# Router logits as four column-tiled partial products with a recombining matmul, plus reordered second norm and PE filler work

A Trainium2 kernel in raw Bass, reviewed for correctness before it was run.

## The reference

~~~python
import math
import jax, jax.numpy as jnp
from jax import lax
import numpy as np
D_MODEL = 1024
BATCH = 1
SEQ = 512
DEPTH = 1
N_Q_HEADS = 8
N_KV_HEADS = 2
HEAD_DIM = 64
ATTN_WIDTH = N_Q_HEADS * HEAD_DIM
WINDOW = 128
BLOCK = 128
CONV_WIDTH = D_MODEL - ATTN_WIDTH
CONV_K = 3
QKV_COLS = (N_Q_HEADS + 2 * N_KV_HEADS) * HEAD_DIM
IN_COLS = QKV_COLS + 3 * CONV_WIDTH
N_EXPERTS = 32
TOP_K = 4
D_FF = D_MODEL
SWIGLU_ALPHA = 1.702
SWIGLU_LIMIT = 7.0
MOE_BLOCK = 128
EPS = 1e-5
kernel_name = "hymba_conv_swa_sink_alibi_moe"
def rmsnorm(x, g):
    x32 = x.astype(jnp.float32)
    y = x32 * lax.rsqrt(jnp.mean(x32 * x32, axis=-1, keepdims=True) + EPS)
    return (y * g.astype(jnp.float32)).astype(x.dtype)
def alibi_slopes(n_heads):
    return jnp.exp2(-8.0 * jnp.arange(1, n_heads + 1, dtype=jnp.float32) / n_heads)
def sliding_window_attention(q, k, v, sinks):
    bsz, s_len = q.shape[0], q.shape[1]
    nb = s_len // BLOCK
    grp = N_Q_HEADS // N_KV_HEADS
    qb = q.reshape(bsz, nb, BLOCK, N_KV_HEADS, grp, HEAD_DIM)
    kb = k.reshape(bsz, nb, BLOCK, N_KV_HEADS, HEAD_DIM)
    vb = v.reshape(bsz, nb, BLOCK, N_KV_HEADS, HEAD_DIM)
    def band(t):
        prev = jnp.concatenate([jnp.zeros_like(t[:, :1]), t[:, :-1]], axis=1)
        return jnp.concatenate([prev, t], axis=2)
    kband, vband = band(kb), band(vb)
    scale = 1.0 / math.sqrt(HEAD_DIM)
    s = jnp.einsum('bnqhgd,bnshd->bnhgqs', qb, kband,
                   preferred_element_type=jnp.float32) * scale
    qi = jnp.arange(BLOCK)[:, None]
    kj = jnp.arange(2 * BLOCK)[None, :]
    dist = qi + BLOCK - kj
    kpos = jnp.arange(nb)[:, None, None] * BLOCK + kj[None] - BLOCK
    valid = (dist >= 0) & (dist < WINDOW) & (kpos >= 0)
    slopes = alibi_slopes(N_Q_HEADS).reshape(N_KV_HEADS, grp)
    s = s - slopes[:, :, None, None] * dist.astype(jnp.float32)
    s = jnp.where(valid[None, :, None, None], s, -jnp.inf)
    sink = sinks.astype(jnp.float32).reshape(N_KV_HEADS, grp)[None, None, :, :, None, None]
    sink = jnp.broadcast_to(sink, s.shape[:-1] + (1,))
    p = jax.nn.softmax(jnp.concatenate([s, sink], axis=-1), axis=-1)[..., :-1]
    o = jnp.einsum('bnhgqs,bnshd->bnqhgd', p.astype(v.dtype), vband)
    return o.reshape(bsz, s_len, ATTN_WIDTH)
def short_conv(b_gate, c_gate, x_in, conv_w):
    u = c_gate * x_in
    s_len = u.shape[1]
    u_pad = jnp.pad(u, ((0, 0), (CONV_K - 1, 0), (0, 0)))
    y = (conv_w[0] * u_pad[:, 0:s_len]
         + conv_w[1] * u_pad[:, 1:s_len + 1]
         + conv_w[2] * u_pad[:, 2:s_len + 2])
    return b_gate * y
def clamped_swiglu(hu):
    x_glu, x_lin = hu[..., :D_FF], hu[..., D_FF:]
    x_glu = jnp.minimum(x_glu, SWIGLU_LIMIT)
    x_lin = jnp.clip(x_lin, -SWIGLU_LIMIT, SWIGLU_LIMIT)
    return x_glu * jax.nn.sigmoid(SWIGLU_ALPHA * x_glu) * (x_lin + 1.0)
def moe(h, w_router, b_router, w1, b1, w2, b2):
    bsz, s_len, d = h.shape
    n_tok = bsz * s_len
    xt = h.reshape(n_tok, d)
    logits = (xt @ w_router + b_router).astype(jnp.float32)
    top_val, top_idx = lax.top_k(logits, TOP_K)
    gates = jax.nn.softmax(top_val, axis=-1).astype(h.dtype)
    nk = n_tok * TOP_K
    e_flat = top_idx.reshape(nk)
    tok_flat = jnp.arange(nk, dtype=jnp.int32) // TOP_K
    g_flat = gates.reshape(nk)
    order = jnp.argsort(e_flat)
    e_sorted, tok_sorted, g_sorted = e_flat[order], tok_flat[order], g_flat[order]
    counts = jnp.bincount(e_flat, length=N_EXPERTS)
    padded = (counts + MOE_BLOCK - 1) // MOE_BLOCK * MOE_BLOCK
    starts = jnp.cumsum(counts) - counts
    pstarts = jnp.cumsum(padded) - padded
    pends = pstarts + padded
    dest = pstarts[e_sorted] + (jnp.arange(nk, dtype=jnp.int32) - starts[e_sorted])
    n_rows = (nk + MOE_BLOCK - 1) // MOE_BLOCK * MOE_BLOCK + N_EXPERTS * MOE_BLOCK
    n_blocks = n_rows // MOE_BLOCK
    row_tok = jnp.full((n_rows,), n_tok, jnp.int32).at[dest].set(tok_sorted)
    row_gate = jnp.zeros((n_rows,), h.dtype).at[dest].set(g_sorted)
    blk_start = jnp.arange(n_blocks, dtype=jnp.int32) * MOE_BLOCK
    blk_expert = jnp.minimum(jnp.searchsorted(pends, blk_start, side='right'), N_EXPERTS - 1)
    x_pad = jnp.concatenate([xt, jnp.zeros((1, d), xt.dtype)], axis=0)
    x_rows = x_pad[row_tok].reshape(n_blocks, MOE_BLOCK, d)
    def expert_block(args):
        xb, e = args
        act = clamped_swiglu(xb @ w1[e] + b1[e])
        return act @ w2[e] + b2[e]
    y_rows = lax.map(expert_block, (x_rows, blk_expert)).reshape(n_rows, d)
    out = jax.ops.segment_sum(y_rows * row_gate[:, None], row_tok, num_segments=n_tok + 1)[:n_tok]
    return out.reshape(bsz, s_len, d)
def setup_inputs(seed: int = 0) -> dict:
    key = jax.random.key(seed)
    ks = jax.random.split(key, 16)
    f32 = jnp.float32
    nrm = lambda k, shape, scale: jax.random.normal(k, shape, f32) * scale
    return {
        'x': nrm(ks[0], (BATCH, SEQ, D_MODEL), 1.0),
        'g_mix': 1.0 + nrm(ks[1], (DEPTH, D_MODEL), 0.02),
        'w_in': nrm(ks[2], (DEPTH, D_MODEL, IN_COLS), D_MODEL ** -0.5),
        'conv_w': nrm(ks[3], (DEPTH, CONV_K, CONV_WIDTH), CONV_K ** -0.5),
        'sinks': nrm(ks[4], (DEPTH, N_Q_HEADS), 0.5),
        'g_attn_out': 1.0 + nrm(ks[5], (DEPTH, ATTN_WIDTH), 0.02),
        'g_conv_out': 1.0 + nrm(ks[6], (DEPTH, CONV_WIDTH), 0.02),
        'w_out': nrm(ks[7], (DEPTH, D_MODEL, D_MODEL), D_MODEL ** -0.5),
        'g_ffn': 1.0 + nrm(ks[8], (DEPTH, D_MODEL), 0.02),
        'w_router': nrm(ks[9], (DEPTH, D_MODEL, N_EXPERTS), D_MODEL ** -0.5),
        'b_router': nrm(ks[10], (DEPTH, N_EXPERTS), 0.01),
        'w1': nrm(ks[11], (DEPTH, N_EXPERTS, D_MODEL, 2 * D_FF), D_MODEL ** -0.5),
        'b1': nrm(ks[12], (DEPTH, N_EXPERTS, 2 * D_FF), 0.02),
        'w2': nrm(ks[13], (DEPTH, N_EXPERTS, D_FF, D_MODEL), D_FF ** -0.5),
        'b2': nrm(ks[14], (DEPTH, N_EXPERTS, D_MODEL), 0.02),
        'g_final': 1.0 + nrm(ks[15], (D_MODEL,), 0.02),
    }
def reference(x, g_mix, w_in, conv_w, sinks, g_attn_out, g_conv_out, w_out,
              g_ffn, w_router, b_router, w1, b1, w2, b2, g_final):
    bsz, s_len, _ = x.shape
    split_at = [ATTN_WIDTH, ATTN_WIDTH + N_KV_HEADS * HEAD_DIM, QKV_COLS,
                QKV_COLS + CONV_WIDTH, QKV_COLS + 2 * CONV_WIDTH]
    for l in range(DEPTH):
        h = rmsnorm(x, g_mix[l])
        p = h @ w_in[l]
        q, k, v, b_gate, c_gate, x_in = jnp.split(p, split_at, axis=-1)
        q = q.reshape(bsz, s_len, N_Q_HEADS, HEAD_DIM)
        k = k.reshape(bsz, s_len, N_KV_HEADS, HEAD_DIM)
        v = v.reshape(bsz, s_len, N_KV_HEADS, HEAD_DIM)
        attn = sliding_window_attention(q, k, v, sinks[l])
        conv = short_conv(b_gate, c_gate, x_in, conv_w[l])
        mix = jnp.concatenate([rmsnorm(attn, g_attn_out[l]),
                               rmsnorm(conv, g_conv_out[l])], axis=-1)
        x = x + mix @ w_out[l]
        h = rmsnorm(x, g_ffn[l])
        x = x + moe(h, w_router[l], b_router[l], w1[l], b1[l], w2[l], b2[l])
    return rmsnorm(x, g_final)
_drawn_inputs = setup_inputs
def setup_inputs(seed=0):
    import zlib
    import numpy as np
    out = dict(_drawn_inputs(seed))
    spreads = {}
    factors = {'b1': 6.77, 'b2': 7.859, 'g_final': 2.865}
    for name, (base, spread) in spreads.items():
        noise = np.random.default_rng([zlib.crc32(name.encode()), seed]).standard_normal(out[name].shape)
        drawn = base * np.exp(spread * noise) if base else spread * noise
        out[name] = __import__('jax').numpy.asarray(drawn.astype(out[name].dtype))
    for name, factor in factors.items():
        out[name] = (out[name] * factor).astype(out[name].dtype)
    return out
~~~

## The kernel before

This version passed the check below.

Parts that the change does not touch are left out, as marked.

~~~python
from contextlib import ExitStack
import concourse.bass as bass
from concourse import mybir
F32 = mybir.dt.float32
F32R = mybir.dt.float32r
BF16 = mybir.dt.bfloat16
I32 = mybir.dt.int32
U32 = mybir.dt.uint32
ALU = mybir.AluOpType
ACT = mybir.ActivationFunctionType
AX_X = mybir.AxisListType.X
P = 128
D = 1024
SEQ = 512
TB = SEQ // P
KT = D // P
HEADS, KV_HEADS, HD = 8, 2, 64
GRP = HEADS // KV_HEADS
AW = HEADS * HD
CW = D - AW
CT = CW // P
CONV_K = 3
QKV = (HEADS + 2 * KV_HEADS) * HD
CONV_COLS = 3 * CW
QKV_TILES = QKV // P
E = 32
TOPK = 4
FF = 1024
SLOT = 2 * FF
W2_SLOTS = 4
W2_K = KT // W2_SLOTS
PER = KT + W2_SLOTS
RING = 20
RING_B = 4
RING_C = 2
FINAL_AT = PER
DMA_SCRATCH = 4096
ROWS_AT = 4
USES = 6
ALPHA = 1.702
LIMIT = 7.0
EPS = 1e-5
NEG = -1e30
UNUSED = 1 << 20
ROWS = SEQ * TOPK
LIST_BLOCKS = SEQ // P
LIST_RANKS = SEQ + P
MAX_OVERFLOW = 32
OVF_ROWS = MAX_OVERFLOW
KINDS = "BBSS" + "BBSBSBS" * 4
BIG = [kind == "B" for kind in KINDS]
N_BIG = sum(BIG)
HALF = P // 2
QUARTER = P // 4
MANY = HALF + QUARTER
PART = MANY * KT
HALVES, QUARTERS = range(2)
GROUP = 4
STATIC = 2
PICKED = 3
PICK_BANKS = (6, 3)
OVF_W = 4
TURNS = (0, 2, 1, 3)
W_OUT_LATE = (3, 4, 5)
W_OUT_EARLY = tuple(c for c in range(KT) if c not in W_OUT_LATE)
W_OUT_ORDER = (0, 1, 2, 3, 6, 7, 4, 5)
W_OUT_PLACES = (6, 7, 4, 5, 0, 1, 2, 3)
LOGIT_BANKS = (6, 0)
TURN_BANKS = (4, 4, 4, 2)
def head_place(h):
    return (h % 2) * (HEADS // 2) + h // 2
def place_head(at):
    return (at % (HEADS // 2)) * 2 + at // (HEADS // 2)
def layer_kernel(nc, x, g_mix, w_in, conv_w, sinks, g_attn_out, g_conv_out, w_out,
                 g_ffn, w_router, b_router, w1, b1, w2, b2, g_final, out):
    ctx = ExitStack()
    with ctx:
        def sb(name, shape, dt=F32):
            return ctx.enter_context(nc.sbuf_tensor(name, shape, dt))
        def sb_r(name, shape, offset, dt=F32R):
            return nc.alloc_sbuf_tensor_at(name, shape, dt, offset=offset)
        def sem(name):
            return ctx.enter_context(nc.semaphore(name))
        h2_dram = nc.dram_tensor("h2_rows", (SEQ, D), F32).ap()
        list_dram = nc.dram_tensor("slot_list", (LIST_RANKS * E, 2), I32).ap()
        y_dram = nc.dram_tensor("expert_rows", (ROWS, D), F32).ap()
        ovf_dram = nc.dram_tensor("overflow_table", (OVF_ROWS, OVF_W), I32).ap()
        X = sb("X", [P, TB, D])
# ... lines 89 to 118 left out
        ring_b = sb_r("ring_b", [P, RING_B, SLOT], nc.sbuf_base - 3 * SLOT * 4, F32)
        early = sb("early", [P, 4 * SEQ + CONV_K - 1])
        bias_split = sb("bias_split", [3 * E, 2 * FF + D], BF16)
        expert_sel = sb("expert_sel", [3 * E, E], BF16)
        bias_sel = sb("bias_sel", [3 * E, 2, P], BF16)
        ident = sb("ident", [P, P])
        earlier = sb("earlier", [P, P], BF16)
        ones_bf = sb("ones_bf", [P, P], BF16)
        ones_col = sb("ones_col", [P, 1])
        upto = sb("upto", [E, E], BF16)
        ident_bf = sb("ident_bf", [E, 3, E], BF16)
        iota_e = sb("iota_e", [P, E])
        iota_o = sb("iota_o", [OVF_ROWS, 1])
        eps_col = sb("eps_col", [P, 1])
        table_use = sb("table_use", [P, 1])
        w_rt = sb("w_rt", [P, KT, E])
        b_rt = sb("b_rt", [P, E])
        gain_col = sb("gain_col", [P, KT])
        gain_chunk = sb("gain_chunk", [P, KT])
# ... lines 138 to 180 left out
        ps = ctx.enter_context(nc.psum_tensor("ps", [P, 8, 512], F32))
# ... lines 182 to 195 left out
        bias_raw = ring1[0:3 * E, spare + HEADS * 2 * P:spare + HEADS * 2 * P + 2 * FF]
        w_qkv_sb = ring2[:, 0:KT * QKV].rearrange("p (k c) -> p k c", k=KT)
        w_out_sb = ring2[:, :].rearrange("p (c j n) -> p c j n", c=KT, j=2)
        w_out_lo = ring2_r[:, :].rearrange("p (c j n) -> p c j n", c=KT, j=2)
        w_out_hi = ring1_r[:, KT // 2 * SLOT:].rearrange("p (c j n) -> p c j n", c=KT, j=2)
        def first_pick(t):
            if t < 2:
                return slots[:, :, :, :].rearrange("p b e w -> p (b e w)").bitcast(F32)[:, t * MANY:(t + 1) * MANY]
            return w_rt[:, :, :].rearrange("p k e -> p (k e)")[:, (t - 2) * MANY:(t - 1) * MANY]
        cur_token = slots[:, LIST_BLOCKS, 0:2, 0:1]
        list_fill = slots[:, :, :, :].rearrange("p b e w -> p (b e w)")
        conv_sq = normed[:, :, :].rearrange("p a (c t) -> p (a c) t", c=2)
        qT = mixer[:, 0:4 * SEQ].rearrange("p (a t) -> p a t", a=HEADS // 2)
        convT = mixer[:, 4 * SEQ:8 * SEQ].rearrange("p (c t) -> p c t", c=CT)
        kT = mixer[:, 8 * SEQ:10 * SEQ].rearrange("p (g t) -> p g t", g=KV_HEADS)
        v_sb = mixer[:, 10 * SEQ:11 * SEQ].rearrange("p (t d) -> p t d", t=TB)
        c_gate = mixer[:, 11 * SEQ:12 * SEQ]
        attnT = qT
        mixT_hi = xnT_hi
# ... lines 215 to 239 left out
        X_SUM, X_STD, X_R, A_STD, C_STD, H_SUM, H_STD, H_R, F_SUM, F_STD, F_R = range(0, 11 * TB, TB)
        def width(view, big):
            return view[:, 0:HALF * KT + (QUARTER * KT if big else 0)]
        B_GLU, B_BOTH, B_LIN, B_Y, B_T = 0, 1, 2, 4, 6
# ... lines 244 to 260 left out
        convy_ready, sq_ready, convT_ready = sem("convy_ready"), sem("sq_ready"), sem("convT_ready")
        probs_turned, pT_act, pT_dve = sem("probs_turned"), sem("pT_act"), sem("pT_dve")
        vT_ready, vT_turned, probs_ready = sem("vT_ready"), sem("vT_turned"), sem("probs_ready")
        pv_done, osq_ready, o_ready, osqs_ready, csqs_ready = sem("pv_done"), sem("osq_ready"), sem("o_ready"), sem("osqs_ready"), sem("csqs_ready")
        sums_done, gstd_ready = sem("sums_done"), sem("gstd_ready")
        wout_hi, wout_lo, mix_hi, mix_lo = sem("wout_hi"), sem("wout_lo"), sem("mix_hi"), sem("mix_lo")
        oproj_done, x2_half, std2_ready, h2_ready = sem("oproj_done"), sem("x2_half"), sem("std2_ready"), sem("h2_ready")
        h2_turned, h2_stored, tokens_ready = sem("h2_turned"), sem("h2_stored"), sem("tokens_ready")
        h2T_a, h2T_b = sem("h2T_a"), sem("h2T_b")
        logits_done, wrt_ready, negtop_ready, gexp_ready = sem("logits_done"), sem("wrt_ready"), sem("negtop_ready"), sem("gexp_ready")
        chosen_ready, rank_done, entries_ready = sem("chosen_ready"), sem("rank_done"), sem("entries_ready")
        first_pick_ready = sem("first_pick_ready")
        pick_ready, tok_summed, sort_ready, order_done, order_ready = sem("pick_ready"), sem("tok_summed"), sem("sort_ready"), sem("order_done"), sem("order_ready")
        counts_done, nb_ready, prefix_done, ovf_ready, ovf_in = sem("counts_done"), sem("nb_ready"), sem("prefix_done"), sem("ovf_ready"), sem("ovf_in")
        list_written, slots_in, tok_ready = sem("list_written"), sem("slots_in"), sem("tok_ready")
        slots_ready, sel_ready = sem("slots_ready"), sem("sel_ready")
        cur_copied, cur_ready = sem("cur_copied"), sem("cur_ready")
        rows_in, rows_cleared = sem("rows_in"), sem("rows_cleared")
        rows_turned, rows_ready = sem("rows_turned"), sem("rows_ready")
# ... lines 280 to 330 left out
        def _(sp):
            with nc.allow_non_contiguous_dma(reason="small parameter columns"):
# ... lines 333 to 353 left out
                sp.dma_start(gain_ffn[:, :], g_ffn[0].partition_broadcast(P)).then_inc(small_in, 16)
                sp.dma_start(w_rt[:, :, :], w_router[0].rearrange("(k p) e -> p k e", p=P)).then_inc(small_in, 16)
                sp.dma_start(b_rt[:, :], b_router[0].partition_broadcast(P)).then_inc(small_in, 16)
                sp.dma_start(gain_col[:, :], g_ffn[0].rearrange("(k p) -> p k", p=P)).then_inc(small_in, 16)
# ... lines 358 to 363 left out
            def load_w2(e, k, r):
                src = w2[0, e].rearrange("(s p j) n -> p s (j n)", p=P, j=2 * W2_K)
                sp.dma_start(ring(r, 2).rearrange("p j n -> p (j n)"), src[:, k // 2, :]).then_inc(slot_in[r], 16)
            def load_first(*slots):
                for n in slots:
                    e, k = divmod(n, KT)
# ... lines 370 to 444 left out
        def _(pe):
# ... lines 446 to 588 left out
            def out_first():
# ... lines 590 to 597 left out
                high_low(1)
            def out_proj(t, n, amid=None):
                if n == 0:
                    pe.wait_ge(mix_lo, t + 1)
# ... lines 602 to 620 left out
            def turn_h2(t):
                pe.wait_ge(x2_half, TB + t + 1)
                if t == 0:
                    pe.wait_ge(gstd_ready, 1)
                elif t < TB - 1:
                    pe.wait_ge(h2T_a, t)
                    pe.wait_ge(h2T_b, t)
                turn_rows(X[:, t, :], TURN_BANKS[t]).then_inc(h2_turned, 1)
            def keep_busy(count):
                for _ in range(count):
                    mm(ps[:, 1, :], bias_sel[:, 0, :], bias_split[:, 0:512], start=True, stop=True)
            def router(t):
                pe.wait_ge(h2T_a, t + 1)
                pe.wait_ge(h2T_b, t + 1)
                if t == 0:
                    pe.wait_ge(wrt_ready, 1)
                elif t == 1:
                    pe.wait_ge(x2_half, 2 * TB - 1)
                else:
                    pe.wait_ge(chosen_ready, t - 1)
                logits = ps[:, LOGIT_BANKS[t % 2], 0:E]
                for k in range(KT):
                    ins = mm(logits, xnT[:, k, t * P:(t + 1) * P], w_rt[:, k, :],
                             start=(k == 0), stop=(k == KT - 1))
                ins.then_inc(logits_done, 1)
            def rank(t):
                pe.wait_ge(chosen_ready, t + 1)
                if t == 0:
                    pe.wait_ge(consts_ready, 2)
                if t == 2:
                    pe.wait_ge(pick_ready, t)
                own = ps[:, 7, t * E:(t + 1) * E]
                ins = mm(own, earlier[:, :], chosen[:, t, :], start=True, stop=(t == 0))
                if t:
# ... lines 655 to 668 left out
            attend(TB - 1)
            out_first()
            out_proj(2, 0)
            out_proj(3, 0)
            out_proj(0, 1)
            out_proj(1, 1)
            turn_h2(0)
            out_proj(2, 1, lambda: router(0))
            turn_h2(1)
            out_proj(3, 1, lambda: router(1))
            turn_h2(2)
            rank(0)
            rank(1)
            turn_h2(3)
            router(2)
            router(3)
            def pick_rows(t, chunks=range(KT)):
                pe.wait_ge(first_pick_ready, t + 1)
                for k in chunks:
                    by_chunk = X[:, t, :].rearrange("p (s q j) -> p s j q", j=2, q=P)
                    ins = mm(ps[:, PICK_BANKS[k // 4], k % 4 * MANY:(k % 4 + 1) * MANY], by_chunk[:, k // 2, k % 2, :], first_pick(t),
                             start=(t == 0 and k % 4 == 0), stop=(t == TB - 1 and k % 4 == 3))
                return ins
            pe.wait_ge(negtop_ready, 3)
            pick_rows(0)
            rank(2)
            pick_rows(1)
            rank(3)
            pe.wait_ge(biases_ready, 2)
            pe.wait_ge(cur_ready, 2)
            keep_busy(1)
            pick_rows(2)
            pick_rows(3).then_inc(rows_turned, 1)
            pe.wait_ge(pick_ready, TB)
            for t in range(TB):
                for part in range(2):
                    ins = mm(ps[:, 5, 1:2], pick[:, 1, t, :], tok_value[:, t, part:part + 1],
                             start=(t == 0 and part == 0), stop=(t == TB - 1 and part == 1))
            ins.then_inc(tok_summed, 1)
            mm(ps[0:E, 4, 0:1], chosen_cum[:, TB, :], ones_bf[:, 0:1], start=True, stop=True)
            mm(ps[0:E, 4, E:2 * E], ones_bf[:, 0:E], chosen_cum[:, TB, :], start=True, stop=True).then_inc(counts_done, 1)
            pe.wait_ge(biases_ready, 2)
            pe.wait_ge(cur_ready, 1)
            w1_bias(BIG[0], 0)
            def order_sums():
                pe.wait_ge(sort_ready, 1)
                mm(ps[0:1, 5, 2 * E:3 * E], expert_no[:, :], in_place[:, :], start=True, stop=True)
                mm(ps[0:3 * E, 5, 3 * E:4 * E], ident_bf[:, :, :].rearrange("e s f -> e (s f)"), in_place[:, :], start=True, stop=True)
                mm(ps[:, 5, 4 * E:6 * E], ones_bf[0:E, :], diag[:, :, :].rearrange("e s f -> e (s f)"), start=True, stop=True).then_inc(order_done, 1)
            def overflow_sums():
                pe.wait_ge(nb_ready, 1)
                mm(ps[0:OVF_ROWS, 4, 6 * E:7 * E], ovf_nb16[:, :], upto[:, :], start=True, stop=True)
# ... lines 721 to 744 left out
            def turn_act_of(i):
# ... lines 746 to 750 left out
                turn(act_v, BIG[i], act_turned)
            def w1_product(big, parity, slot, x_of, amid={}):
                for k0 in range(0, KT, GROUP):
                    for k in range(k0, k0 + GROUP):
# ... lines 755 to 764 left out
                    for k in range(k0, k0 + GROUP if big else k0):
                        w = ring(slot(k)[0])[:, 0, :]
                        for q in range(4):
                            mm(ps[q * QUARTER:(q + 1) * QUARTER, B_BOTH, :], x_of(k)[1], quarter_cols(w, q),
                               start=False, stop=(k == KT - 1), tile_position=(0, q * QUARTER)).then_inc(slot_used, 1 + q // 2)
            def w2_product(big, parity, slot, bank):
                for half in range(2):
                    mm(ps[half * HALF:(half + 1) * HALF, bank, :], bias_sel[:, parity, half * HALF:(half + 1) * HALF],
                       bias_split[:, 2 * FF + half * 512:2 * FF + (half + 1) * 512], start=True, stop=False).then_inc(w2_begun, 1 if big else 3)
                for q in range(4 if big else 0):
                    mm(ps[q * QUARTER:(q + 1) * QUARTER, bank + 1, 0:256], bias_sel[:, parity, q * QUARTER:(q + 1) * QUARTER],
                       bias_split[:, 2 * FF + q * 256:2 * FF + (q + 1) * 256], start=True, stop=False,
                       tile_position=(0, q * QUARTER)).then_inc(w2_begun, 1)
                steps = [(s, j) for s in range(W2_SLOTS) for j in range(W2_K)]
                for at in range(0, len(steps), GROUP):
# ... lines 780 to 788 left out
                    for s, j in steps[at:at + GROUP if big else at]:
                        for q in range(4):
# ... lines 791 to 793 left out
                            if j == W2_K - 1:
                                ins.then_inc(slot_used, 1 + q // 2)
            def third_sums():
                pe.wait_ge(pick_ready, 2 * TB)
                for t in range(TB):
# ... lines 799 to 802 left out
            def first_product(i, parity):
                if i:
                    pe.wait_ge(cur_ready, i + 1)
                    pe.wait_ge(glu_ready, i)
                    pe.wait_ge(lin_ready, i)
                    w1_bias(BIG[i], parity)
                pe.wait_ge(rows_ready, 2 * (i + 1))
                amid = {}
                if i == 0:
                    amid = {1: order_sums, 3: overflow_sums, GROUP: third_sums}
                elif i == 1:
                    amid = {GROUP: lambda: turn_act_of(0)}
                w1_product(BIG[i], parity, lambda k: (w1_slot(i, k) % RING, *arrived[w1_slot(i, k)]),
                           x_of_lines if i < PICKED else x_of_parts,
                           amid)
            def second_product(i, parity, bank):
                pe.wait_ge(actT_ready, 2 * (i + 1))
                w2_product(BIG[i], parity, lambda k: (w2_slot(i, k) % RING, *arrived[w2_slot(i, k)]), bank)
            def compute(i, parity):
# ... lines 822 to 834 left out
            def overflow(o, i):
# ... lines 836 to 839 left out
                pe.wait_ge(rows_ready, i * 2 + 2)
                pe.wait_ge(cur_ready, i + 1)
                def slot(c):
                    return c, slot_in[spare_slot(c)], (o + 1) * 16 + landed[spare_slot(c)]
# ... lines 844 to 851 left out
        def _(dve):
# ... lines 853 to 885 left out
            def bias_rest(part):
# ... lines 887 to 889 left out
                v.tensor_tensor(bias_split[E:2 * E, cols], raw[E:2 * E, :], bias_split[E:2 * E, cols], ALU.subtract)
                v.tensor_tensor(raw[2 * E:3 * E, :], raw[2 * E:3 * E, :], bias_split[2 * E:3 * E, cols], ALU.subtract).then_inc(bias_res, 1)
            def bias_low(part):
                raw, at = bias_parts[part]
                cols = slice(at, at + raw.shape[1])
                dve.wait_ge(bias_mid, part + 1)
                v.tensor_tensor(bias_split[2 * E:3 * E, cols], raw[2 * E:3 * E, :], bias_split[2 * E:3 * E, cols], ALU.subtract).then_inc(biases_ready, 1)
            low_tile(0)
            low_xn(TB - 1)
# ... lines 899 to 916 left out
            def attended(n):
                dve.wait_ge(osq_ready, n + 1)
                v.tensor_tensor(attnT[:, :, n * P:(n + 1) * P], ps[:, 6 + n % 2, :].rearrange("p (c t) -> p c t", c=CT),
                                g_attn[:, :].unsqueeze(2).to_broadcast([P, CT, P]), ALU.mult).then_inc(o_ready, 1)
                v.tensor_reduce(attn_sqs[:, n * P:(n + 1) * P], attn_sq[:, :].rearrange("p (c t) -> p t c", c=CT), AX_X, ALU.add).then_inc(osqs_ready, 1)
            def biased_scores(n, g):
# ... lines 923 to 947 left out
            dve.wait_ge(small_in, 16 * 10)
            v.tensor_tensor(w_rt[:, :, :], w_rt[:, :, :], gain_col[:, :].unsqueeze(2).to_broadcast([P, KT, E]), ALU.mult).then_inc(wrt_ready, 1)
            for n in range(TB):
                k0 = 0 if n else 1
# ... lines 952 to 1007 left out
            then(v.reciprocal(r_group[:, :, :].rearrange("p g t -> p (g t)"), stat[:, A_STD:A_STD + 2 * TB]))
            def residual(t, n):
                dve.wait_ge(oproj_done, n * TB + t + 1)
                if n == 0:
                    dve.wait_ge(x_in[t], 32)
                xt = X[:, t, n * 512:(n + 1) * 512]
                then(v.scalar_tensor_tensor(out=xt, in0=ps[:, 2 * (t % 2), :], scalar=r_group[:, 0, t:t + 1], in1=xt, op0=ALU.mult, op1=ALU.add))
                v.scalar_tensor_tensor(out=xt, in0=ps[:, 2 * (t % 2) + 1, :], scalar=r_group[:, 1, t:t + 1],
                                       in1=xt, op0=ALU.mult, op1=ALU.add).then_inc(x2_half, 1)
            def second_norm(t):
                dve.wait_ge(std2_ready, t + 1)
                if t >= 2:
                    dve.wait_ge(h2_stored, 16 * t)
                then(v.reciprocal(stat[:, H_R + t:H_R + t + 1], stat[:, H_STD + t:H_STD + t + 1]))
                by_pair = normed[:, t % 2, :].rearrange("p (s j q) -> p j s q", j=2, q=P)
                for j in range(2):
                    src, gain = (at.rearrange("p (s q j) -> p j s q", j=2, q=P)[:, j, :, :] for at in (X[:, t, :], gain_ffn[:, :]))
                    v.scalar_tensor_tensor(out=by_pair[:, j, :, :], in0=src, scalar=stat[:, H_R + t:H_R + t + 1], in1=gain,
                                           op0=ALU.mult, op1=ALU.mult).then_inc(h2_ready, 1)
            def turned_h2(t):
                dve.wait_ge(h2_turned, t + 1)
                v.tensor_copy(xnT[:, 4:8, t * P:(t + 1) * P],
                              ps[:, TURN_BANKS[t] + 1, :].rearrange("p (k t) -> p k t", k=4)).then_inc(h2T_b, 1)
            def select(t):
                b = t % 2
                dve.wait_ge(logits_done, t + 1)
                then(v.scalar_tensor_tensor(out=logit[:, b, :], in0=ps[:, LOGIT_BANKS[b], 0:E], scalar=stat[:, H_R + t:H_R + t + 1], in1=b_rt[:, :],
                                            op0=ALU.mult, op1=ALU.add))
# ... lines 1036 to 1048 left out
            def place(first, end):
                dve.wait_ge(rank_done, end)
                if first == 0:
                    dve.wait_ge(consts_ready, 3)
                    dve.wait_ge(list_written, 16)
                tiles = slice(first, end)
                then(v.scalar_tensor_tensor(out=own_rank[:, tiles, :], in0=chosen[:, tiles, 0:2], scalar=-1024.0,
# ... lines 1056 to 1063 left out
            residual(1, 0)
            low_mix(3)
            low_w_out(4)
            low_w_out(5)
            residual(2, 0)
            low_w_out(6)
            low_w_out(7)
            residual(3, 0)
            residual(0, 1)
            second_norm(0)
            residual(1, 1)
            turned_h2(0)
            second_norm(1)
            residual(2, 1)
            turned_h2(1)
            second_norm(2)
            select(0)
            select(1)
            residual(3, 1)
            turned_h2(2)
            place(0, 2)
            turned_h2(3)
            second_norm(3)
            select(2)
            select(3)
            place(2, 4)
            dve.wait_ge(tok_summed, 1)
            v.tensor_scalar(tok_static[:, 1:STATIC], ps[:, 5, 1:STATIC], 16384.0, None, ALU.add).then_inc(tok_ready, 1)
            then(v.tensor_copy(ranks[:, :, :].rearrange("p t e -> p (t e)"), ps[:, 7, 0:TB * E]))
            for t in range(TB):
                gates(t)
            COUNT, KEY, RANK, PLACE, SMALL, MORE, BLOCKS = range(7)
            col = [sort_f[:, n:n + 1] for n in range(7)]
            dve.wait_ge(counts_done, 1)
            then(v.scalar_tensor_tensor(out=ovf_m[:, 0, :], in0=ps[0:E, 4, E:2 * E], scalar=float(E), in1=key_bonus[:, :], op0=ALU.mult, op1=ALU.add))
            then(v.scalar_tensor_tensor(out=col[KEY], in0=ps[0:E, 4, 0:1], scalar=float(E), in1=own_bonus[:, :], op0=ALU.mult, op1=ALU.add))
# ... lines 1100 to 1111 left out
            for n in range(2, -(-(SEQ + QUARTER) // MANY)):
                then(v.tensor_scalar(col[MORE], col[COUNT], float(n * MANY), None, ALU.is_gt))
                then(v.tensor_tensor(col[BLOCKS], col[BLOCKS], col[MORE], ALU.add))
            v.tensor_copy(ovf_nb16[:, :], col[BLOCKS].to_broadcast([E, OVF_ROWS])).then_inc(nb_ready, 1)
            dve.wait_ge(order_done, 1)
            v.tensor_copy(order_row[:, :], ps[0:1, 5, 2 * E:3 * E]).then_inc(order_ready, 1)
            dve.wait_ge(cur_ready, 2)
            v.tensor_copy(expert_sel[:, :], ps[0:3 * E, 5, 3 * E:4 * E]).then_inc(sel_ready, 1)
            v.tensor_copy(where[:, :], ps[:, 5, 4 * E:6 * E])
# ... lines 1121 to 1252 left out
        def _(act):
# ... lines 1254 to 1309 left out
            act.wait_ge(proj_done, 4)
            a.activation(qT[:, 2, :], ps[:, 7, :], ACT.Copy).then_inc(proj_act, 1)
            high_tile(5)
            bias_middle(1)
            act.wait_ge(proj_done, 6)
            a.activation(c_gate, ps[:, 5, :], ACT.Copy).then_inc(vT_ready, 1)
            act.sem_inc(proj_act, 1)
            for part in range(3):
                high_tile(QKV_TILES + part)
            act.wait_ge(vT_turned, 1)
            a.activation(v_sb, ps[:, 6, :].rearrange("p (t d) -> p t d", t=TB), ACT.Copy).then_inc(proj_act, 1)
            def square_attended(n):
                act.wait_ge(pv_done, 2 * (n + 1))
# ... lines 1323 to 1325 left out
            def high_w_out(order):
                if order == 0:
                    act.wait_ge(wout_early, 16 * len(W_OUT_EARLY))
                    act.wait_ge(biases_ready, 2)
                elif order == 2:
                    act.wait_ge(scores_read, 2 * TB)
# ... lines 1332 to 1337 left out
                c = W_OUT_ORDER[order]
                a.activation(w_out_hi[:, W_OUT_PLACES[c], :, :], w_out_sb[:, c, :, :], ACT.Copy).then_inc(wout_hi, 1)
            def high_mix(t):
                act.wait_ge(o_ready, t + 1)
                act.wait_ge(convT_ready, CT)
                rows = slice(t * P, (t + 1) * P)
                a.activation(mixT_hi[:, 0:CT, rows], attnT[:, :, rows], ACT.Copy)
                a.activation(mixT_hi[:, CT:KT, rows], convT[:, :, rows], ACT.Copy).then_inc(mix_hi, 1)
            for n in range(TB):
                k0 = 0 if n else 1
# ... lines 1348 to 1359 left out
                if n >= 1:
                    act.wait_ge(u_ready, n)
                a.activation(c_gate, ps[:, gate_bank(n), :], ACT.Copy).then_inc(c_ready, 1)
                if n >= 1:
                    square_attended(n - 1)
                if n == TB - 1:
                    high_w_out(2)
                for at in (0, 2):
# ... lines 1368 to 1371 left out
                    a.activation(probsT[:, 2 * c:2 * c + 2, k0:2, :],
                                 ps[:, 4, :].rearrange("p (h k t) -> p h k t", h=2, k=2)[:, :, k0:2, :], ACT.Copy).then_inc(pT_act, 1)
                act.wait_ge(convy_ready, n + 1)
                a.activation(conv_sq[:, n, :], conv_y[:, :], ACT.Square).then_inc(sq_ready, 1)
# ... lines 1376 to 1383 left out
            act.wait_ge(sums_done, 1)
            a.activation(stat[:, A_STD:A_STD + 2 * TB], ps[:, 4, 0:2 * TB], ACT.Sqrt, scale=1.0 / CW, bias=eps_col[:, :]).then_inc(gstd_ready, 1)
            def turned_h2(t):
                act.wait_ge(h2_turned, t + 1)
                a.activation(xnT[:, 0:4, t * P:(t + 1) * P], ps[:, TURN_BANKS[t], :].rearrange("p (k t) -> p k t", k=4),
                             ACT.Copy).then_inc(h2T_a, 1)
            def gate_exp(t):
                act.wait_ge(negtop_ready, t + 1)
                a.activation(top_x[:, t, :], top8[:, t, 0:TOPK], ACT.Exp, bias=rt_small[:, t, 0:1],
                             accum_out=rt_small[:, t, 1:2]).then_inc(gexp_ready, 1)
            def squares_h2(t):
                act.wait_ge(x2_half, TB + t + 1)
                row_std(X[:, t, :], waste, D, H_SUM + t, H_STD + t, std2_ready)
            def store_h2(t):
                act.wait_ge(h2_ready, 2 * (t + 1))
                act.dma_start(h2_tiles[t, :, :], normed[:, t % 2, :]).then_inc(h2_stored, 16)
            load_sqrt()
            squares_h2(0)
            store_h2(0)
            squares_h2(1)
            turned_h2(0)
            store_h2(1)
            squares_h2(2)
            turned_h2(1)
            store_h2(2)
            turned_h2(2)
            squares_h2(3)
            turned_h2(3)
            store_h2(3)
            for t in range(TB):
                gate_exp(t)
            def turned(out, big, done):
                a.activation(out[:, 0:4, :], ps[:, B_T, :].rearrange("p (c t) -> p c t", c=4), ACT.Copy).then_inc(done, 1 if big else 2)
                if big:
                    a.activation(out[:, 4:6, :], ps[:, B_T + 1, 0:2 * P].rearrange("p (c t) -> p c t", c=2), ACT.Copy).then_inc(done, 1)
            def turned_rows(i, big):
                act.wait_ge(rows_turned, i + 1)
                if isinstance(i, int) and i == 0:
# ... lines 1422 to 1426 left out
                elif isinstance(i, int) and i < PICKED:
                    for b in range(2):
                        a.activation(rowsT[:, 4 * b:4 * b + 4, :], ps[:, B_T + b, 0:4 * MANY].rearrange("p (k t) -> p k t", k=4), ACT.Copy).then_inc(rows_ready, 1)
                else:
                    turned(blockT, big, rows_ready)
# ... lines 1432 to 1434 left out
            def sigmoid(i, big):
# ... lines 1436 to 1438 left out
                a.activation(width(sig, big), width(glu_c, big), ACT.Sigmoid, scale=ALPHA).then_inc(sig_ready, 1)
            def gated(big, parity, bank, gates):
                if big:
                    a.activation(gated_y[:, parity, 512:768], ps[:, bank + 1, 0:256], ACT.Copy, scale=gates[:, QUARTERS, 1:2].bitcast(F32))
                a.activation(gated_y[:, parity, 0:512], ps[:, bank, :], ACT.Copy, scale=gates[:, HALVES, 1:2].bitcast(F32)).then_inc(y_ready, 1)
            def result(i, parity, bank):
                act.wait_ge(slot_used, USES * (w2_slot(i, W2_SLOTS - 1) + 1))
                if i == 0:
# ... lines 1447 to 1474 left out
            for t in range(TB):
                act.wait_ge(sum_ready, (TOPK - 1) * TB + t + 1)
                a.activation(y_rows(1, t), X[:, t, :], ACT.Square, accum_out=stat[:, F_SUM + t:F_SUM + t + 1]).then_inc(act_final, 1)
                act.wait_ge(act_final, t + 1)
                a.activation(stat[:, F_STD + t:F_STD + t + 1], stat[:, F_SUM + t:F_SUM + t + 1], ACT.Sqrt, scale=1.0 / D, bias=eps_col[:, :]).then_inc(fstd_ready, 1)
        @block.gpsimd
        def _(pool):
            g = nc.gpsimd
            chain = [0]
            def then(ins):
                chain[0] += 1
                ins.then_inc(pool_step, 1)
                pool.wait_ge(pool_step, chain[0])
            def keep_unless_zero(view, base, pattern, mult, fill):
                return g.affine_select(out=view, in_=view, compare_op=ALU.not_equal, fill=fill, base=base,
                                       pattern=pattern, channel_multiplier=mult)
# ... lines 1491 to 1511 left out
            pool.sem_inc(alibi_ready, 1)
            g.dma_start(list_dram.rearrange("(p r) w -> p (r w)", p=P), list_fill).then_inc(list_written, 16)
            for s in range(3):
                then(keep_unless_zero(ident_bf[:, s, :], 0, [[-1, E]], 1, 1.0))
            then(g.affine_select(out=earlier[:, :], in_=earlier[:, :], compare_op=ALU.is_gt, fill=0.0, base=0,
                                 pattern=[[1, P]], channel_multiplier=-1))
            then(g.affine_select(out=upto[:, :], in_=upto[:, :], compare_op=ALU.is_ge, fill=0.0, base=0,
                                 pattern=[[1, E]], channel_multiplier=-1))
            for s in range(3):
                then(keep_unless_zero(expert_sel[:, :], -s * E, [[-1, E]], 1, 1.0))
            g.iota(iota_e[:, :], [[1, E]], base=0, channel_multiplier=0, allow_small_or_imprecise_dtypes=True)
            g.iota(iota_o[:, :], [[0, 1]], base=0, channel_multiplier=1, allow_small_or_imprecise_dtypes=True)
            g.iota(first_row[:, :], [[P * TOPK, TB]], base=0, channel_multiplier=TOPK, allow_small_or_imprecise_dtypes=True)
            g.iota(tok_value[:, :, 0:1], [[0, TB], [0, 1]], base=0, channel_multiplier=1, allow_small_or_imprecise_dtypes=True)
            g.iota(tok_value[:, :, 1:2], [[P, TB], [0, 1]], base=-16384, channel_multiplier=0, allow_small_or_imprecise_dtypes=True)
            g.iota(expert_no[:, :], [[0, 1]], base=0, channel_multiplier=1, allow_small_or_imprecise_dtypes=True)
            then(g.memset(half_col[:, :], 1.0))
            g.affine_select(out=half_col[:, :], in_=half_col[:, :], compare_op=ALU.is_ge, fill=0.0, base=-HALF,
                            pattern=[[0, 1]], channel_multiplier=1)
            then(g.memset(quarter_col[:, :], 3.0))
# ... lines 1532 to 1545 left out
            def select(parity, place):
                g.tensor_copy(bias_sel[:, parity, :], expert_sel[:, place].to_broadcast([3 * E, P])).then_inc(cur_ready, 1)
            for b in range(2):
                select(b, slice(b, b + 1))
# ... lines 1550 to 1584 left out
            def scatter(i, parity):
# ... lines 1586 to 1588 left out
                if BIG[i]:
                    g.indirect_dma_start(y_quarters, bass.IndirectOffsetOnAxis(slots[:, QUARTERS, i, 0:1], 0), gated_y[:, parity, 512:768], None,
                                         bounds_check=last_quarter_row, oob_is_err=False).then_inc(y_out[parity], 16)
            pool.wait_ge(h2_stored, 16 * TB)
            pool.wait_ge(rows_cleared, 1)
            pool.wait_ge(tok_ready, 1)
            fetch(1)
            pool.wait_ge(list_written, 16)
            pool.wait_ge(entries_ready, TB + 1)
            for t in range(TB):
                for k in range(TOPK):
                    g.indirect_dma_start(list_dram, bass.IndirectOffsetOnAxis(row_i[:, t, k:k + 1], 0), entry[:, t, k, :], None,
                                         bounds_check=LIST_RANKS * E - 1, oob_is_err=False).then_inc(list_written, 16)
            pool.wait_ge(tok_ready, 2)
            pool.wait_ge(rows_turned, 2)
            fetch(2)
            pool.wait_ge(list_written, 16 * (1 + TB * TOPK))
            in_sbuf = slots[:, :, :, :].rearrange("p b e w -> p b (e w)")
            for h in range(2):
                g.dma_start(in_sbuf[h * HALF:(h + 1) * HALF, HALVES, :], list_rows[0:HALF, :]).then_inc(slots_in, 16)
            for q in range(4):
                g.dma_start(in_sbuf[q * QUARTER:(q + 1) * QUARTER, QUARTERS, :], list_rows[HALF:MANY, :]).then_inc(slots_in, 16)
            pool.wait_ge(slots_in, 16 * 6)
            pool.wait_ge(tokens_ready, 1)
# ... lines 1613 to 1664 left out
_INS = ["x", "g_mix", "w_in", "conv_w", "sinks", "g_attn_out", "g_conv_out", "w_out",
        "g_ffn", "w_router", "b_router", "w1", "b1", "w2", "b2", "g_final"]
def kernel(**inputs):
# ... lines 1668 to 1673 left out
    for name in _INS:
        a = _np.ascontiguousarray(inputs[name])
        arrays[f"in_{name}"] = a
        args.append(nc.dram_tensor(f"in_{name}", a.shape, _mybir.dt.from_np(a.dtype), kind="ExternalInput").ap())
    args.append(nc.dram_tensor("out", (1, SEQ, D), F32, kind="ExternalOutput").ap())
# ... lines 1679 to 1682 left out
~~~

## The change

The router product is turned round so that the 32-column router weights are stationary and four chunks share the PE array as column tiles. Each tile adds up two chunks in its own PSUM quadrant. ScalarE then copies the 128-row stack into a spare part of `slots`, and one matmul with a stacked identity sums the four groups and turns the result back to token rows. The second norm is split so that its scale is ready early and the last row write leaves the critical path, and filler matmuls on constant ones keep the PE clock warm.

~~~diff
--- before.py
+++ after.py
@@ -58,8 +58,9 @@
 GROUP = 4
 STATIC = 2
 PICKED = 3
 PICK_BANKS = (6, 3)
+PARTS_AT = 128
 OVF_W = 4
 TURNS = (0, 2, 1, 3)
 W_OUT_LATE = (3, 4, 5)
 W_OUT_EARLY = tuple(c for c in range(KT) if c not in W_OUT_LATE)
@@ -124,8 +125,9 @@
         ident = sb("ident", [P, P])
         earlier = sb("earlier", [P, P], BF16)
         ones_bf = sb("ones_bf", [P, P], BF16)
         ones_col = sb("ones_col", [P, 1])
+        stacked = sb("stacked", [P, E])
         upto = sb("upto", [E, E], BF16)
         ident_bf = sb("ident_bf", [E, 3, E], BF16)
         iota_e = sb("iota_e", [P, E])
         iota_o = sb("iota_o", [OVF_ROWS, 1])
@@ -201,8 +203,9 @@
         def first_pick(t):
             if t < 2:
                 return slots[:, :, :, :].rearrange("p b e w -> p (b e w)").bitcast(F32)[:, t * MANY:(t + 1) * MANY]
             return w_rt[:, :, :].rearrange("p k e -> p (k e)")[:, (t - 2) * MANY:(t - 1) * MANY]
+        logit_parts = slots[:, :, :, :].rearrange("p b e w -> p (b e w)").bitcast(F32)[:, 2 * MANY:2 * MANY + P]
         cur_token = slots[:, LIST_BLOCKS, 0:2, 0:1]
         list_fill = slots[:, :, :, :].rearrange("p b e w -> p (b e w)")
         conv_sq = normed[:, :, :].rearrange("p a (c t) -> p (a c) t", c=2)
         qT = mixer[:, 0:4 * SEQ].rearrange("p (a t) -> p a t", a=HEADS // 2)
@@ -266,8 +269,9 @@
         wout_hi, wout_lo, mix_hi, mix_lo = sem("wout_hi"), sem("wout_lo"), sem("mix_hi"), sem("mix_lo")
         oproj_done, x2_half, std2_ready, h2_ready = sem("oproj_done"), sem("x2_half"), sem("std2_ready"), sem("h2_ready")
         h2_turned, h2_stored, tokens_ready = sem("h2_turned"), sem("h2_stored"), sem("tokens_ready")
         h2T_a, h2T_b = sem("h2T_a"), sem("h2T_b")
+        parts_done, parts_ready = sem("parts_done"), sem("parts_ready")
         logits_done, wrt_ready, negtop_ready, gexp_ready = sem("logits_done"), sem("wrt_ready"), sem("negtop_ready"), sem("gexp_ready")
         chosen_ready, rank_done, entries_ready = sem("chosen_ready"), sem("rank_done"), sem("entries_ready")
         first_pick_ready = sem("first_pick_ready")
         pick_ready, tok_summed, sort_ready, order_done, order_ready = sem("pick_ready"), sem("tok_summed"), sem("sort_ready"), sem("order_done"), sem("order_ready")
@@ -627,23 +631,28 @@
                     pe.wait_ge(h2T_b, t)
                 turn_rows(X[:, t, :], TURN_BANKS[t]).then_inc(h2_turned, 1)
             def keep_busy(count):
                 for _ in range(count):
-                    mm(ps[:, 1, :], bias_sel[:, 0, :], bias_split[:, 0:512], start=True, stop=True)
+                    mm(ps[:, 1, :], ones_bf[:, :], ones_bf[:, 0:1].to_broadcast([P, 512]), start=True, stop=True)
             def router(t):
                 pe.wait_ge(h2T_a, t + 1)
-                pe.wait_ge(h2T_b, t + 1)
                 if t == 0:
                     pe.wait_ge(wrt_ready, 1)
                 elif t == 1:
                     pe.wait_ge(x2_half, 2 * TB - 1)
                 else:
                     pe.wait_ge(chosen_ready, t - 1)
-                logits = ps[:, LOGIT_BANKS[t % 2], 0:E]
+                bank = LOGIT_BANKS[t % 2]
                 for k in range(KT):
-                    ins = mm(logits, xnT[:, k, t * P:(t + 1) * P], w_rt[:, k, :],
-                             start=(k == 0), stop=(k == KT - 1))
-                ins.then_inc(logits_done, 1)
+                    g = k % 4
+                    if k == 4:
+                        pe.wait_ge(h2T_b, t + 1)
+                    ins = mm(ps[g * E:(g + 1) * E, bank, PARTS_AT:PARTS_AT + P], w_rt[:, k, :], xnT[:, k, t * P:(t + 1) * P],
+                             start=(k < 4), stop=(k >= 4), tile_position=(0, g * E))
+                ins.then_inc(parts_done, 1)
+            def logits(t):
+                pe.wait_ge(parts_ready, t + 1)
+                mm(ps[:, LOGIT_BANKS[t % 2], 0:E], logit_parts, stacked[:, :], start=True, stop=True).then_inc(logits_done, 1)
             def rank(t):
                 pe.wait_ge(chosen_ready, t + 1)
                 if t == 0:
                     pe.wait_ge(consts_ready, 2)
@@ -674,15 +683,21 @@
             out_proj(1, 1)
             turn_h2(0)
             out_proj(2, 1, lambda: router(0))
             turn_h2(1)
+            logits(0)
             out_proj(3, 1, lambda: router(1))
             turn_h2(2)
+            logits(1)
             rank(0)
+            keep_busy(2)
             rank(1)
             turn_h2(3)
             router(2)
+            keep_busy(2)
             router(3)
+            logits(2)
+            logits(3)
             def pick_rows(t, chunks=range(KT)):
                 pe.wait_ge(first_pick_ready, t + 1)
                 for k in chunks:
                     by_chunk = X[:, t, :].rearrange("p (s q j) -> p s j q", j=2, q=P)
@@ -693,11 +708,9 @@
             pick_rows(0)
             rank(2)
             pick_rows(1)
             rank(3)
-            pe.wait_ge(biases_ready, 2)
-            pe.wait_ge(cur_ready, 2)
-            keep_busy(1)
+            keep_busy(3)
             pick_rows(2)
             pick_rows(3).then_inc(rows_turned, 1)
             pe.wait_ge(pick_ready, TB)
             for t in range(TB):
@@ -808,9 +821,9 @@
                     w1_bias(BIG[i], parity)
                 pe.wait_ge(rows_ready, 2 * (i + 1))
                 amid = {}
                 if i == 0:
-                    amid = {1: order_sums, 3: overflow_sums, GROUP: third_sums}
+                    amid = {2: order_sums, GROUP: overflow_sums, GROUP + 2: third_sums}
                 elif i == 1:
                     amid = {GROUP: lambda: turn_act_of(0)}
                 w1_product(BIG[i], parity, lambda k: (w1_slot(i, k) % RING, *arrived[w1_slot(i, k)]),
                            x_of_lines if i < PICKED else x_of_parts,
@@ -1013,13 +1026,14 @@
                 xt = X[:, t, n * 512:(n + 1) * 512]
                 then(v.scalar_tensor_tensor(out=xt, in0=ps[:, 2 * (t % 2), :], scalar=r_group[:, 0, t:t + 1], in1=xt, op0=ALU.mult, op1=ALU.add))
                 v.scalar_tensor_tensor(out=xt, in0=ps[:, 2 * (t % 2) + 1, :], scalar=r_group[:, 1, t:t + 1],
                                        in1=xt, op0=ALU.mult, op1=ALU.add).then_inc(x2_half, 1)
+            def norm_scale(t):
+                dve.wait_ge(std2_ready, t + 1)
+                then(v.reciprocal(stat[:, H_R + t:H_R + t + 1], stat[:, H_STD + t:H_STD + t + 1]))
             def second_norm(t):
-                dve.wait_ge(std2_ready, t + 1)
                 if t >= 2:
-                    dve.wait_ge(h2_stored, 16 * t)
-                then(v.reciprocal(stat[:, H_R + t:H_R + t + 1], stat[:, H_STD + t:H_STD + t + 1]))
+                    dve.wait_ge(h2_stored, 16 * (t - 1))
                 by_pair = normed[:, t % 2, :].rearrange("p (s j q) -> p j s q", j=2, q=P)
                 for j in range(2):
                     src, gain = (at.rearrange("p (s q j) -> p j s q", j=2, q=P)[:, j, :, :] for at in (X[:, t, :], gain_ffn[:, :]))
                     v.scalar_tensor_tensor(out=by_pair[:, j, :, :], in0=src, scalar=stat[:, H_R + t:H_R + t + 1], in1=gain,
@@ -1069,25 +1083,29 @@
             low_w_out(6)
             low_w_out(7)
             residual(3, 0)
             residual(0, 1)
+            norm_scale(0)
             second_norm(0)
             residual(1, 1)
             turned_h2(0)
+            norm_scale(1)
             second_norm(1)
             residual(2, 1)
             turned_h2(1)
+            norm_scale(2)
             second_norm(2)
             select(0)
             select(1)
             residual(3, 1)
             turned_h2(2)
             place(0, 2)
             turned_h2(3)
-            second_norm(3)
+            norm_scale(3)
             select(2)
             select(3)
             place(2, 4)
+            second_norm(3)
             dve.wait_ge(tok_summed, 1)
             v.tensor_scalar(tok_static[:, 1:STATIC], ps[:, 5, 1:STATIC], 16384.0, None, ALU.add).then_inc(tok_ready, 1)
             then(v.tensor_copy(ranks[:, :, :].rearrange("p t e -> p (t e)"), ps[:, 7, 0:TB * E]))
             for t in range(TB):
@@ -1396,20 +1414,31 @@
                 row_std(X[:, t, :], waste, D, H_SUM + t, H_STD + t, std2_ready)
             def store_h2(t):
                 act.wait_ge(h2_ready, 2 * (t + 1))
                 act.dma_start(h2_tiles[t, :, :], normed[:, t % 2, :]).then_inc(h2_stored, 16)
+            def keep_parts(t):
+                act.wait_ge(parts_done, t + 1)
+                if t == 0:
+                    act.wait_ge(list_written, 16)
+                else:
+                    act.wait_ge(logits_done, t)
+                a.activation(logit_parts, ps[:, LOGIT_BANKS[t % 2], PARTS_AT:PARTS_AT + P], ACT.Copy).then_inc(parts_ready, 1)
             load_sqrt()
             squares_h2(0)
             store_h2(0)
             squares_h2(1)
             turned_h2(0)
             store_h2(1)
+            keep_parts(0)
             squares_h2(2)
             turned_h2(1)
             store_h2(2)
+            keep_parts(1)
             turned_h2(2)
             squares_h2(3)
             turned_h2(3)
+            keep_parts(2)
+            keep_parts(3)
             store_h2(3)
             for t in range(TB):
                 gate_exp(t)
             def turned(out, big, done):
@@ -1518,8 +1547,11 @@
             then(g.affine_select(out=upto[:, :], in_=upto[:, :], compare_op=ALU.is_ge, fill=0.0, base=0,
                                  pattern=[[1, E]], channel_multiplier=-1))
             for s in range(3):
                 then(keep_unless_zero(expert_sel[:, :], -s * E, [[-1, E]], 1, 1.0))
+            then(g.memset(stacked[:, :], 0.0))
+            for s in range(4):
+                then(keep_unless_zero(stacked[:, :], -s * E, [[-1, E]], 1, 1.0))
             g.iota(iota_e[:, :], [[1, E]], base=0, channel_multiplier=0, allow_small_or_imprecise_dtypes=True)
             g.iota(iota_o[:, :], [[0, 1]], base=0, channel_multiplier=1, allow_small_or_imprecise_dtypes=True)
             g.iota(first_row[:, :], [[P * TOPK, TB]], base=0, channel_multiplier=TOPK, allow_small_or_imprecise_dtypes=True)
             g.iota(tok_value[:, :, 0:1], [[0, TB], [0, 1]], base=0, channel_multiplier=1, allow_small_or_imprecise_dtypes=True)
~~~

## The check

The check is the build for the chip, then a run in the instruction-level simulator with its race detector on. The run must end, and the outputs must be finite and agree with the reference within bounds. The ways it can end:

A. it passes
B. a data race: two accesses to the same memory (SBUF, PSUM or DRAM) that nothing orders, a PSUM bank conflict among them
C. a semaphore race: a wait that different increments can meet, or an increment or clear that is not ordered with a wait and can change what the wait sees
D. deadlock or hang: instructions wait on each other for ever, whether the build finds the cycle, the simulator stops, or the run times out
E. NaN or inf turns up in an output or on the way
F. wrong values: finite, but they differ from the reference by more than the check allows
G. a read of memory that was never written or still holds another tile's data, or an access out of bounds
H. the build refuses the kernel: no space, an operand or instruction that the hardware rules do not allow, or a check of the builder such as low-precision accumulation
I. the chip stops the program with an error

## The review, before the run

**Partial products.** For each `g = k % 4`, chunk k<4 starts and chunk k+4 accumulates in partitions 32g..32g+31, columns 128..255. The Trainium skill's PSUM page limits a start's clearing to the bank and the quadrants written, so the four open groups do not disturb each other. `w1_product` already uses the same tile positions. `h2T_b` is awaited before k=4, the first chunk that VectorE copies.

**Recombination.** `stacked[p,e]` is 1 where p%32==e, so the product gives [token, expert] in fp32. Only the summation order changes.

**Banks 6 and 0.**
- PE writes the parts, `parts_done` releases ScalarE, and `parts_ready` releases `logits(t)`.
- `logits_done` releases `select`, and `router(2)` and `router(3)` wait for `chosen_ready` 1 and 2.
- `router(1)` waits for `x2_half` 7, so `residual(2, 1)` has left banks 0 and 1. This also clears bank 1 for `keep_busy`.
- `pick_rows` still waits for `negtop_ready` 3. Safe.

**`logit_parts`.** The list fill is 640·32·2/128 = 320 words per partition. The view is 192..319, so it fits after the two first picks (0..191). `list_written` 16 orders it after the fill DMA. `logits_done >= t` protects reuse of the single buffer. `cur_token` overlaps it, but appears to be used much later.

**Deadlock.**
- `select(1)` needs `logits(1)`, which needs `keep_parts(1)`. ScalarE reaches that after `store_h2(2)`, and `second_norm(2)` precedes `select(0)` on VectorE.
- `turn_h2(3)` needs `residual(3, 1)`, which follows `select(1)`.
- `store_h2(3)` now waits through `place(2, 4)` for `rank(3)`. Nothing on that path visibly needs later ScalarE work.
- The `amid` keys 2, 4 and 6 keep their order. No cycle found.

**Dropped waits.** `keep_busy` no longer reads the biases. `w1_bias(BIG[0], 0)` still waits for `biases_ready` 2 and `cur_ready` 1, and parity 1 waits for `cur_ready` 2.

**Space.** `stacked` adds 128 bytes per partition in a tight layout. Two more semaphores should fit.

**Doubt 1, least trusted: `stacked`.** GpSimd writes it after `g.dma_start(list_dram..., list_fill)` and after `earlier`. Its first reader is `logits(0)`, whose only wait is `pe.wait_ge(parts_ready, t + 1)`.
- ScalarE's `keep_parts(0)` waits for `list_written` 16. That DMA was issued before `stacked` was written, so it carries no order for it.
- The wait that covers the later constants is `pe.wait_ge(consts_ready, 2)`, which sits in `rank(0)`. PE runs `logits(0)` and `logits(1)` before `rank(0)`.
- VectorE's visible wait, `consts_ready` 3, is in `place(0, 2)`, also later.
- No visible path orders the GpSimd writes before the PE read. By time the constants are long finished, so the values would be right, but an order-based detector would report it. Only an earlier wait in omitted lines would close this.

**Doubt 2: `h2_stored`.** `second_norm(2)` now waits for 16 instead of 32.
- `store_h2(0)` and `store_h2(1)` can both be in flight on this one semaphore, since ScalarE does not wait for `h2_stored` between them.
- The Trainium skill's DMA page says that a later DMA's partial increments can fill an earlier one's count and that completion is not FIFO. So 16 does not prove that store 0 has finished reading `normed[:, 0]`.
- At t=3 the wait is 32 with three stores issued, the same ambiguity.
- The old count, 16·t, was the total issued so far and had no such hole.

**Which comes first.** `second_norm(2)` follows `norm_scale(2)`, which needs `squares_h2(2)`. ScalarE runs that after `keep_parts(0)`, which already releases `logits(0)`. The unordered `stacked` read would therefore be met before the ambiguous wait.

Chances: A 0.23, B 0.37, C 0.30, D 0.02, E 0.01, F 0.02, G 0.01, H 0.04, I 0.00.
Forecast: B

## The result

The version failed with a semaphore race.

~~~text
SemaphoreRace: DVE (I-7344) waits for semaphore $180 h2_stored >= 16, which can be met by Activation (I-8343) (incremented it to 16) and also by Activation (I-8351) (incremented it to 32): on hardware the wait may pass after either.
~~~

## The repair

A later version passed the same check. Against the failing version:

~~~diff
--- before.py
+++ after.py
@@ -678,20 +678,19 @@
             attend(TB - 1)
             out_first()
             out_proj(2, 0)
             out_proj(3, 0)
             out_proj(0, 1)
             out_proj(1, 1)
             turn_h2(0)
             out_proj(2, 1, lambda: router(0))
             turn_h2(1)
-            logits(0)
-            out_proj(3, 1, lambda: router(1))
+            out_proj(3, 1, lambda: (logits(0), router(1)))
             turn_h2(2)
             logits(1)
             rank(0)
             keep_busy(2)
             rank(1)
             turn_h2(3)
             router(2)
             keep_busy(2)
             router(3)
@@ -1026,19 +1025,19 @@
                 xt = X[:, t, n * 512:(n + 1) * 512]
                 then(v.scalar_tensor_tensor(out=xt, in0=ps[:, 2 * (t % 2), :], scalar=r_group[:, 0, t:t + 1], in1=xt, op0=ALU.mult, op1=ALU.add))
                 v.scalar_tensor_tensor(out=xt, in0=ps[:, 2 * (t % 2) + 1, :], scalar=r_group[:, 1, t:t + 1],
                                        in1=xt, op0=ALU.mult, op1=ALU.add).then_inc(x2_half, 1)
             def norm_scale(t):
                 dve.wait_ge(std2_ready, t + 1)
                 then(v.reciprocal(stat[:, H_R + t:H_R + t + 1], stat[:, H_STD + t:H_STD + t + 1]))
             def second_norm(t):
                 if t >= 2:
-                    dve.wait_ge(h2_stored, 16 * (t - 1))
+                    dve.wait_ge(h2_stored, 16 * t)
                 by_pair = normed[:, t % 2, :].rearrange("p (s j q) -> p j s q", j=2, q=P)
                 for j in range(2):
                     src, gain = (at.rearrange("p (s q j) -> p j s q", j=2, q=P)[:, j, :, :] for at in (X[:, t, :], gain_ffn[:, :]))
                     v.scalar_tensor_tensor(out=by_pair[:, j, :, :], in0=src, scalar=stat[:, H_R + t:H_R + t + 1], in1=gain,
                                            op0=ALU.mult, op1=ALU.mult).then_inc(h2_ready, 1)
             def turned_h2(t):
                 dve.wait_ge(h2_turned, t + 1)
                 v.tensor_copy(xnT[:, 4:8, t * P:(t + 1) * P],
                               ps[:, TURN_BANKS[t] + 1, :].rearrange("p (k t) -> p k t", k=4)).then_inc(h2T_b, 1)
~~~

## Which parts matter

Each of these was run through the same check:

- only the part of the repair at lines 687 to 688 (from `logits(0)`) of the failing version: failed with a semaphore race, as before
- only the part of the repair at lines 1035 to 1035 (from `dve.wait_ge(h2_stored, 16 * (t - 1))`) of the failing version: passed the check

## Why

The faulty line is in `second_norm`, for t >= 2: `dve.wait_ge(h2_stored, 16 * (t - 1))`. It protects `normed[:, t % 2, :]`, which `second_norm(2)` overwrites and which `store_h2(0)` reads by DMA. The intent of 16 at t = 2 is that the first store alone has finished.

All stores add to one semaphore: `act.dma_start(h2_tiles[t, :, :], normed[:, t % 2, :]).then_inc(h2_stored, 16)`. ScalarE does not wait for `store_h2(0)` to end before it issues `store_h2(1)`. Its only wait in `store_h2` is `act.wait_ge(h2_ready, 2 * (t + 1))`, and `h2_ready` rises by 2 per `second_norm`.

The code order on VectorE is `second_norm(0)`, `second_norm(1)`, then `second_norm(2)`. When VectorE stands at the wait of `second_norm(2)`, `h2_ready` can already be 4. `store_h2(1)` waits for exactly 4, so stores 0 and 1 may both be in flight.

The wait asks for 16 out of a possible 32. The message says so: `h2_stored >= 16` on DVE can be met by the Activation DMA that brings the count to 16 and by the one that brings it to 32. Only t = 2 gives 16 in this expression, so the waiter is `second_norm(2)`. At 16 per store, the two increments are those of `store_h2(0)` and `store_h2(1)`. Store 2 cannot take part, because it needs `h2_ready` 6, which `second_norm(2)` itself supplies.

By the same arithmetic t = 3 waits for 32, with up to three stores (48) issued. The tool reported only the earlier wait.

The change weakened a sound count. Previously the wait was `16 * t`, which equals everything that can have been issued: 32 at t = 2 and 48 at t = 3. The next store depends on the waiting norm, so the full total has one meaning, that every issued store is complete.

The repair puts `16 * t` back. The part runs decide the matter. With the `h2_stored` line alone the version passed. With only the move of `logits(0)` into the `amid` of `out_proj(3, 1, ...)` it failed with a semaphore race as before. So the `logits(0)` move has nothing to do with this fault.

The line cures the fault, since it makes the wait imply what the overwrite needs. It also waits for a store that the buffer does not need, so the overlap sought by the smaller count is given up. One semaphore per half of `normed` would let the norm wait only for the store of its own half. That is not run.

The run with only the wait repaired also bears on `stacked`. It kept `logits(0)` in its place, and the race detector reported nothing. Which line orders the GpSimd writes of `stacked` before the PE reads them is not visible in the printed code, and the evidence does not settle it.

## On a chip

Yes, it could do harm: by the Trainium skill's DMA page, a copy's 16 increments come from engines that finish independently, and two copies in flight on one semaphore can fill each other's count. For example, eight engines done with both stores make 16 while the other eight may still be reading `normed[:, 0, :]`, so `second_norm(2)` could overwrite it and wrong rows would be stored in `h2_rows`. This rests on that page and the code; no chip run is shown.

## The review in hindsight

The review named the cause, in Doubt 2, with the right count, the right two stores and the reason why `16 * t` had no such hole. It then chose B and gave C the smaller chance.

The step that went wrong is the weight put on Doubt 1: "No visible path orders the GpSimd writes before the PE read." That was true of the printed lines, but large stretches of the PE program ahead of `logits(0)` are left out, and the review itself conceded that "an earlier wait in omitted lines would close this." An unseen order was weighed above a fault that was fully seen. The run with only the `h2_stored` line repaired passed, so the race that Doubt 1 expected was not reported.

The "Which comes first" paragraph built on that assumption and settled the letter. Doubt 2 rested on printed lines: the stores, their `h2_ready` waits and the lowered count are all printed. It should have carried the forecast.

## What to carry to other kernels

When several DMAs add to one semaphore, list at each wait the DMAs that can already have been issued. A value below their full total is doubtful, since increments of different DMAs can make it up. The full total means that all of them have landed, provided that no further DMA on that semaphore can be issued before the wait passes; check that too. Where a later transfer can be issued before an older one has ended, a change that lowers such a count to wait for the older one only needs a semaphore per buffer in flight, or it must keep the full total. When forecasting, prefer a fault whose every line is visible over one that needs a wait to be absent from lines not shown.
